# A change to a kernel

A Trainium2 kernel in raw Bass for eight cores. Each change is traced through the code before it is run; then its result is given, and at the end why.

## The inputs

From the reference program:

~~~python
D_MODEL = 1024
BATCH = 8
SEQ = 4096
DEPTH = 1
D_MIX = D_MODEL
D_A = D_MIX // 2
D_B = D_MIX - D_A
N_HEADS_A = 4
HEAD_DIM_A = D_A // N_HEADS_A
CHUNK = 128
POOL_WINDOWS = (2, 4, 8, 16)
N_POOL_GROUPS = len(POOL_WINDOWS)
POOL_GROUP_DIM = D_B // N_POOL_GROUPS
D_FF = 4 * D_MODEL
N_MOD = 6
EPS = 1e-6
def setup_inputs(seed: int = 0) -> dict:
    key = jax.random.key(seed)
    ks = jax.random.split(key, 20)
    f32 = jnp.float32
    nrm = lambda k, shape, scale: jax.random.normal(k, shape, f32) * scale
    return {
        "x": nrm(ks[0], (BATCH, SEQ, D_MODEL), 1.0),
        "c": nrm(ks[1], (BATCH, D_MODEL), 1.0),
        "w_ada": nrm(ks[2], (D_MODEL, N_MOD * D_MODEL), 0.5 * D_MODEL ** -0.5),
        "b_ada": nrm(ks[3], (N_MOD * D_MODEL,), 0.01),
        "norm1_pre": 1.0 + nrm(ks[4], (D_MODEL,), 0.02),
        "norm1_post": 1.0 + nrm(ks[5], (D_MODEL,), 0.02),
        "w_in": nrm(ks[6], (D_MODEL, 2 * D_A + D_B), D_MODEL ** -0.5),
        "w_spatial": nrm(ks[7], (N_HEADS_A, CHUNK, CHUNK), 0.5 * CHUNK ** -0.5),
        "b_spatial": 1.0 + nrm(ks[8], (N_HEADS_A, CHUNK), 0.02),
        "ln_v_gain": 1.0 + nrm(ks[9], (D_A,), 0.02),
        "ln_v_bias": nrm(ks[10], (D_A,), 0.02),
        "w_pool": nrm(ks[11], (N_POOL_GROUPS, POOL_GROUP_DIM, POOL_GROUP_DIM), POOL_GROUP_DIM ** -0.5),
        "b_pool": nrm(ks[12], (N_POOL_GROUPS, POOL_GROUP_DIM), 0.02),
        "pool_scale": 1.0 + nrm(ks[13], (D_B,), 0.02),
        "w_out": nrm(ks[14], (D_MIX, D_MODEL), D_MIX ** -0.5),
        "norm2_pre": 1.0 + nrm(ks[15], (D_MODEL,), 0.02),
        "norm2_post": 1.0 + nrm(ks[16], (D_MODEL,), 0.02),
        "w_fc1": nrm(ks[17], (DEPTH, D_MODEL, D_FF), D_MODEL ** -0.5)[0],
        "w_fc2": nrm(ks[18], (D_FF, D_MODEL), D_FF ** -0.5),
    }
~~~

## The kernel

This version passes the check below. Parts that the changes do not touch are left out, as marked.

~~~python
import contextlib
import numpy as np
import concourse.bass as bass
import concourse.mybir as mybir
from concourse.bass_utils import run_bass_kernel_spmd
F32 = mybir.dt.float32
BF16 = mybir.dt.bfloat16
I32 = mybir.dt.int32
AF = mybir.ActivationFunctionType
ALU = mybir.AluOpType
D = 1024
SEQ = 4096
T = 256
NJ = 32
EPS = 1e-6
C_C, C_N1, C_N2, C_LG, C_LB, C_BP, C_PS, C_RC, C_BA, C_BB = 0, 8, 16, 24, 28, 32, 36, 40, 104, 136
NCV = 40 + 64 + 32 + 4
G1, SH1, G2, SH2 = 32, 0, 40, 16
ADA = (4, 5, 6, 7, 0, 1, 2, 3, 8, 9, 10, 11)
NB = len(ADA)
LATE = (4, 3, 5)
CH_COL = {0: 0, 1: 8, 3: 16, 4: 24}
MB = (6, 7)
FB = (4, 5)
STEADY = {3: 3, 4: 4, 5: 5, 6: 6, 8: 8, 10: 10, 11: 11, 13: 13, 14: 14, 15: 15}
FIRST = {0: 4, 1: 5, 2: 6, 4: 8, 6: 10, 7: 11, 13: 13, 14: 14, 15: 15}
def stage(i, jp):
    return (FIRST if i == 0 else STEADY).get(jp, 0)
class Count:
    def __init__(self, sem):
        self.sem = sem
        self.n = 0
    def up(self, ins):
        self.n += 1
        ins.then_inc(self.sem, 1)
    def wait(self, e):
        e.wait_ge(self.sem, self.n)
SEMS = (
    "l_cv", "l_g1", "l_g2", "l_bt", "l_ws", "l_mk", "l_id", "l_wp", "l_win0", "l_win1", "l_wzT", "l_psb", "l_wout",
    "l_fc1_0", "l_fc1_1", "l_fc1_2", "l_fc1_3",
    "l_wa0", "l_wa1", "l_wa2", "l_wa3", "l_wa4", "l_wa5", "l_wa6", "l_wa7", "l_wa8", "l_wa9", "l_ba0", "l_ba1", "l_x0", "l_x1", "l_x2", "st_x0", "st_x1", "st_x2",
    "f2p0", "f2p1", "f2p2", "f2p3", "f2w0", "f2w1", "f2w2", "f2w3", "f2r0", "f2r1", "f2r2", "f2r3",
    "p_ada", "p_col", "p_red", "p_bt", "p_tr", "p_z", "p_u", "p_v", "p_sp", "p_fold", "p_o", "p_fc1", "p_fc2",
    "a_th", "a_wsp", "a_sq1", "a_sq2", "a_h1", "a_h2", "a_t1", "a_t2", "a_z", "a_u", "a_vg", "a_vq",
    "a_sqm", "a_relu", "a_sqf",
    "d_sc", "d_scb", "d_unit", "d_gb", "d_row", "d_gp", "d_mc", "d_wm", "d_bt", "d_step", "d_r1", "d_r2", "d_h1", "d_h2", "d_t1",
    "d_t2", "d_zc", "d_yb", "d_fold", "d_bb", "d_rm", "d_ssms", "d_ssfs", "d_rf", "d_rv", "d_vn", "d_evs", "d_gm", "d_res", "d_gf", "d_resf",
    "g_init", "g_ya", "g_hid",
)
def build(NT=16):
    S_ = NT * T
    nc = bass.Bass("TRN2", target_bir_lowering=False)
    def dt_in(name, shape):
        return nc.dram_tensor(name, shape, F32, kind="ExternalInput").ap()
    x_d = dt_in("x", [S_, D])
    cvec_d = dt_in("cvec", [128, NCV])
    n1pb_d = dt_in("n1pb", [128, D])
    n2pb_d = dt_in("n2pb", [128, D])
    bspb_d = dt_in("bspb", [128, 512])
    mask_d = dt_in("mask", [128, 512])
    wspT_d = dt_in("wspT", [128, 512])
    ident_d = dt_in("ident", [128, 128])
    wpool_d = dt_in("wpool", [128, 512])
    wzT_d = dt_in("wzT", [128, 4096])
    psb_d = dt_in("psb", [128, 512])
    bada_d = dt_in("bada", [1, 2048])
    wada_d = dt_in("wada", [128, 8 * 3072])
    wadb_d = dt_in("wadb", [128, 8 * 3072])
    win_d = dt_in("w_in", [128, 8 * 1024])
    wout_d = dt_in("w_out", [128, 8 * 1024])
    fc1_d = dt_in("w_fc1", [128, 4 * 8 * 1024])
    fc2_d = dt_in("w_fc2", [4096, D])
    out_d = nc.dram_tensor("out", [S_, D], F32, kind="ExternalOutput").ap()
    fc2s_d = nc.dram_tensor("fc2s", [4096, D], BF16, kind="Internal").ap()
    with contextlib.ExitStack() as st:
        def sb(name, shape, dt):
            return st.enter_context(nc.sbuf_tensor(name, shape, dt))
        w_in_sb = sb("w_in_sb", [128, 8, 1536], BF16)
        w_out_sb = sb("w_out_sb", [128, 8, 1024], BF16)
        fc1_sb = sb("fc1_sb", [128, 4, 8, 1024], BF16)
        fc2buf = sb("fc2buf", [128, 4, 2, 1024], BF16)
        wsp_sb = sb("wsp_sb", [128, 4, 128], BF16)
        wpool_sb = sb("wpool_sb", [128, 4, 128], BF16)
# ... lines 84 to 98 left out
        Z = sb("Z", [128, 4, 272], F32)
# ... lines 100 to 103 left out
        rl = sb("rl", [128, 2, 512], F32)
        hid = sb("hid", [128, 3, 512], BF16)
        ps = st.enter_context(nc.psum_tensor("ps", [128, 8, 512], F32))
        S = {n: st.enter_context(nc.semaphore(n)) for n in SEMS}
        def bank_bf(b):
            return ps[:, b, :].bitcast(BF16)
        def stg4(ti):
            return tmp[:, ti, :] if ti < 2 else vg[:, ti - 2, :]
        def xs(slot, s):
            return xb[:, slot, s * 1024:(s + 1) * 1024]
        top = [0]
        def smcol(n):
            a = top[0]
            top[0] += n
            assert top[0] <= 96
            return a
# ... lines 120 to 137 left out
        def home8(slot):
            if slot >= 8:
                return fc2buf[:, 2 * slot - 16:2 * slot - 14, :, :].rearrange("p a j n -> p (a j n)").bitcast(F32)
            return fc1_flat[:, slot * 4096:(slot + 1) * 4096].bitcast(F32)
        def wa_stage(n):
            return home8(n % 8).rearrange("p (k c) -> p k c", c=256)
        PAIR_HOME = ((4, 5, 6, 7), (0, 1, 2, 3), (8, 9, 2, 3))
        def unit(v, k):
            return home8(PAIR_HOME[v][k // 2])[:, (k % 2) * 1024:(k % 2 + 1) * 1024]
        def home_loads(slot, v, j):
            first = len([n for n in range(NB) if n % 8 == slot])
            return first + len([1 for a in range(3) for b in range(4) if (a, b) <= (v, j) and PAIR_HOME[a][b] == slot])
        def ada_bank(n):
            return (4, 5)[n % 2] if n < 10 else (2, 3)[n % 2]
        def is_gate(n):
            return ADA[n] // 4 == 2
        def rows_upto(n):
            return min(n, 8)
        def fc1_home(c):
            return (c + 2) % 4
        def rows2(dram, i):
            return dram[i * T:(i + 1) * T, :].rearrange("(s p) d -> p s d", p=128)
        def slab_rows(dram, q):
            return dram[q * 256:(q + 1) * 256, :].rearrange("(j p) n -> p j n", p=128)
        def wb_tile(q):
            return 1 + (q + q // 4) % 4
        def from_host(G):
            return G // 16 <= wb_tile(G % 16)
        def writes_back(G):
            return G >= 0 and G // 16 == wb_tile(G % 16)
        def slab_loads(G):
            same = range(G % 4, G + 1, 4)
            first = len([g for g in same if from_host(g)])
            return first, len(same) - first
        def slab_writes(G):
            return len([g for g in range(G % 4, G + 1, 4) if writes_back(g)])
        def slab_free(e, G):
            if G >= 4:
                e.wait_ge(S["p_fc2"], G - 3)
                if writes_back(G - 4):
                    e.wait_ge(S["f2w%d" % (G % 4)], 16 * slab_writes(G - 4))
        def sp_slab(e, G):
            if G >= 16 * NT or from_host(G):
                return
            q = G % 16
            slab_free(e, G)
            e.wait_ge(S["f2w%d" % (q % 4)], 16 * slab_writes(16 * wb_tile(q) + q))
            e.dma_start(out=fc2buf[:, G % 4, :, :], in_=slab_rows(fc2s_d, q)).then_inc(S["f2r%d" % (G % 4)], 16)
        def sp_write_back(e, G):
            if G >= 16 * NT or not writes_back(G):
                return
            e.wait_ge(S["f2p%d" % (G % 4)], 16 * slab_loads(G)[0])
            e.dma_start(out=slab_rows(fc2s_d, G % 16), in_=fc2buf[:, G % 4, :, :]).then_inc(S["f2w%d" % (G % 4)], 16)
        def sp_store(e, i, s):
            e.wait_ge(S["d_resf"], 4 * i + 2 * s + 2)
            at = i * T + s * 128
            e.dma_start(out=out_d[at:at + 128, :], in_=xs(i % 3, s)).then_inc(S["st_x%d" % (i % 3)], 16)
        def sp_x_load(e, i):
            if i >= 3:
                e.wait_ge(S["st_x%d" % (i % 3)], 32 * (i // 3))
            e.dma_start(out=xb[:, i % 3, :].rearrange("p (s d) -> p s d", s=2),
                        in_=rows2(x_d, i)).then_inc(S["l_x%d" % (i % 3)], 16)
        def sp_ada(e, n):
            if n >= 8:
                e.wait_ge(S["p_ada"], n - 7)
            e.dma_start(out=wa_stage(n), in_=wada_v[:, n, :, :]).then_inc(S["l_wa%d" % (n % 8)], 16)
        def sp_late(e, v, j):
            slot = PAIR_HOME[v][j]
            if v < 2:
                e.wait_ge(S["p_ada"], slot + 1 + (8 if v == 1 else 0))
            elif slot == 2:
                e.wait_ge(S["d_unit"], 15)
            elif slot == 3:
                e.wait_ge(S["p_red"], 2)
            e.dma_start(out=home8(slot), in_=wadb_v[:, v, j, :]).then_inc(S["l_wa%d" % slot], 16)
        def sync_program(e):
# ... lines 214 to 252 left out
            for sl in range(min(3, NT)):
                e.wait_ge(S["st_x%d" % sl], 32 * len(range(sl, NT, 3)))
        def pool_slab(e, G):
            if G >= 16 * NT or not from_host(G):
                return
            slab_free(e, G)
            if G < 4:
                e.wait_ge(S["d_unit"], 19 if G < 2 else 21)
            e.dma_start(out=fc2buf[:, G % 4, :, :], in_=slab_rows(fc2_d, G % 16)).then_inc(S["f2p%d" % (G % 4)], 16)
        def pool_fc1(e, c):
            if c % 2 == 0:
                e.wait_ge(S["d_unit"], 5 if c == 0 else 13)
            else:
                e.wait_ge(S["p_red"], c)
            e.dma_start(out=fc1_sb[:, fc1_home(c), :, :].rearrange("p k n -> p (k n)"),
                        in_=fc1_v[:, c, :]).then_inc(S["l_fc1_%d" % c], 16)
        def pool_mix(e, i, m):
            if m == 8:
                for s in range(2):
                    e.wait_ge(S["d_evs"], 2 * i + s + 1)
                    if s == 0:
                        e.wait_ge(S["a_u"], 2 * i + 2)
                        if i > 0:
                            e.wait_ge(S["p_o"], 4 * i)
                    e.tensor_tensor(out=yT[:, 0:4, s * 128:(s + 1) * 128], in0=tmpS[:, s, :, :],
                                    in1=ubf[:, :, s * 128:(s + 1) * 128], op=ALU.mult).then_inc(S["g_ya"], 1)
        def gpsimd_program(e):
# ... lines 280 to 283 left out
            e.dma_start(out=ident[:], in_=ident_d[:, :]).then_inc(S["l_id"], 16)
            e.wait_ge(S["p_ada"], 6)
            for hh in range(2):
                e.dma_start(out=w_in_sb[:, hh * 4:(hh + 1) * 4, 0:1024],
# ... lines 288 to 293 left out
            pool_slab(e, 1)
            for i in range(NT):
                for jp in range(16):
                    n = 16 * i + jp
                    e.wait_ge(S["a_relu"], n + 1)
                    if n >= 3:
                        e.wait_ge(S["p_fc2"], n - 2)
                    e.tensor_tensor(out=hid[:, jp % 3, :], in0=rl[:, jp % 2, :], in1=rl[:, jp % 2, :],
                                    op=ALU.mult).then_inc(S["g_hid"], 1)
                    if jp >= 2:
                        pool_slab(e, n + 2)
                    elif n == 1:
                        pool_slab(e, 2)
                        pool_slab(e, 3)
                        pool_fc1(e, 2)
                    if n == 3:
                        pool_fc1(e, 3)
                    if i + 1 < NT:
                        pool_mix(e, i + 1, stage(i, jp))
                pool_slab(e, 16 * i + 18)
                pool_slab(e, 16 * i + 19)
        def pe_transposes(e, n, act_h, dve_h, act_t, dve_t, i):
            for s in range(2):
                e.wait_ge(S[act_h] if s == 0 else S[dve_h], i + 1)
                if n == 1 and i > 0:
                    e.wait_ge(S["a_t2"] if s == 0 else S["d_t2"], i)
                if n == 2:
                    e.wait_ge(S["d_gm"], 4 * i + 4)
                for k in range(8):
                    ins = e.transpose(out=bank_bf(MB[s])[:, k * 128:(k + 1) * 128],
                                      in_=hbf[:, s, k * 128:(k + 1) * 128], identity=ident[:])
                ins.then_inc(S["p_tr"], 1)
        def pe_mix(e, i, m):
            hT = hP[:, i % 2]
            if m == 4:
                pe_transposes(e, 1, "a_h1", "d_h1", "a_t1", "d_t1", i)
            elif m == 5:
                e.wait_ge(S["a_t1"], i + 1)
                e.wait_ge(S["d_t1"], i + 1)
                for gp_ in range(2):
                    for gg in range(2):
                        g = gp_ * 2 + gg
                        for k in range(8):
                            ins = e.matmul(ps[:, MB[gp_], gg * T:(gg + 1) * T],
                                           lhsT=w_in_sb[:, k, 1024 + g * 128:1024 + (g + 1) * 128],
                                           rhs=hT[:, k, :], start=(k == 0), stop=(k == 7))
                    ins.then_inc(S["p_z"], 1)
            elif m == 6:
                for cp in range(2):
                    e.wait_ge(S["a_z"], 2 * i + cp + 1)
                    for cc in range(2):
                        c = cp * 2 + cc
                        for k in range(8):
                            ins = e.matmul(ps[:, MB[cp], cc * T:(cc + 1) * T], lhsT=w_in_sb[:, k, c * 128:(c + 1) * 128],
                                           rhs=hT[:, k, :], start=(k == 0), stop=(k == 7))
                    ins.then_inc(S["p_u"], 1)
                for s in range(2):
                    e.wait_ge(S["a_u"], 2 * i + s + 1)
                    for k in range(8):
                        ins = e.matmul(ps[:, MB[s], :], lhsT=hT[:, k, s * 128:(s + 1) * 128],
                                       rhs=w_in_sb[:, k, 512:1024], start=(k == 0), stop=(k == 7))
                    ins.then_inc(S["p_v"], 1)
            elif m == 8:
                for s in range(2):
                    e.wait_ge(S["d_vn"], 2 * i + s + 1)
                    e.wait_ge(S["a_vg"], 2 * i + s + 1)
                    for h in range(4):
                        ins = e.matmul(ps[:, MB[s], h * 128:(h + 1) * 128], lhsT=vn[:, s, h * 128:(h + 1) * 128],
                                       rhs=wsp_sb[:, h, :], start=True, stop=True)
                    ins.then_inc(S["p_sp"], 1)
            elif m in (10, 11):
                s = m - 10
                if s == 0:
                    e.wait_ge(S["g_ya"], 2 * i + 2)
                    e.wait_ge(S["d_yb"], 4 * i + 4)
                for hf in range(2):
                    if s == 1:
                        e.wait_ge(S["d_gm"], 4 * i + hf + 1)
                    for k in range(8):
                        ins = e.matmul(ps[:, MB[hf], :], lhsT=yT[:, k, s * 128:(s + 1) * 128],
                                       rhs=w_out_sb[:, k, hf * 512:(hf + 1) * 512], start=(k == 0), stop=(k == 7))
                    ins.then_inc(S["p_o"], 1)
            elif m == 15:
                pe_transposes(e, 2, "a_h2", "d_h2", "a_t2", "d_t2", i)
        def pe_fc2(e, i, jp):
            n = 16 * i + jp
            sl = n % 4
            e.wait_ge(S["g_hid"], n + 1)
            if from_host(n):
                e.wait_ge(S["f2p%d" % sl], 16 * slab_loads(n)[0])
            else:
                e.wait_ge(S["f2r%d" % sl], 16 * slab_loads(n)[1])
            if jp == 0 and i > 0:
                e.wait_ge(S["d_gf"], 4 * i)
            for jj in range(2):
                j = jp * 2 + jj
                for s in range(2):
                    for hf in range(2):
                        ins = e.matmul(ps[:, 2 * s + hf, :], lhsT=hid[:, jp % 3, jj * T + s * 128:jj * T + (s + 1) * 128],
                                       rhs=fc2buf[:, sl, jj, hf * 512:(hf + 1) * 512], start=(j == 0), stop=(j == NJ - 1))
            ins.then_inc(S["p_fc2"], 1)
        def pe_ada(e, n):
            bank = ada_bank(n)
            e.wait_ge(S["l_wa%d" % (n % 8)], 16 * (n // 8 + 1))
            if n >= 10:
                e.wait_ge(S["d_fold"], 32)
            elif n >= 2:
                e.wait_ge(S["d_row"], n - 1)
            if is_gate(n):
                at = (ADA[n] % 4) * 256
                for k in range(8):
                    e.matmul(ps[:, bank, 0:256], lhsT=scb[:, k, :], rhs=wa_stage(n)[:, k, :], start=(k == 0), stop=False)
                e.wait_ge(S["l_ba0"], 16)
                e.matmul(ps[:, bank, 0:256], lhsT=ones[0:1, :], rhs=bada_row[:, at:at + 256],
                         start=False, stop=True).then_inc(S["p_ada"], 1)
                return
            for k in range(8):
                ins = e.matmul(ps[0:1, bank, 0:256], lhsT=scv[:, k:k + 1], rhs=wa_stage(n)[:, k, :],
                               start=(k == 0), stop=(k == 7))
            ins.then_inc(S["p_ada"], 1)
        def pe_ada_col(e, n):
            b = ADA[n]
            row = rows_upto(n)
            e.wait_ge(S["d_row"], row + 1)
            col0 = CH_COL[b // 4] + (b % 4) * 2
            for q in range(2):
                ins = e.matmul(ps[:, 0, col0 + q:col0 + q + 1], lhsT=mrow[0:1, row % 2, q * 128:(q + 1) * 128],
                               rhs=ones[0:1, 0:1], start=True, stop=True)
            ins.then_inc(S["p_col"], 1)
        def pe_late(e, v):
            e.wait_ge(S["d_unit"], 8 * v + 8)
            acc = unit(v, 7)
            if v < 2:
                e.wait_ge(S["d_mc"], 1)
                col0 = CH_COL[LATE[v]]
                for j in range(8):
                    ins = e.matmul(ps[:, 0, col0 + j:col0 + j + 1], lhsT=acc[:, j * 128:(j + 1) * 128], rhs=ones[:, 0:1],
                                   start=True, stop=True)
            else:
                e.wait_ge(S["a_vg"], 4)
                for hf in range(2):
                    ins = e.matmul(ps[:, MB[hf], :], lhsT=ones[:, :], rhs=acc[:, hf * 512:(hf + 1) * 512],
                                   start=True, stop=True)
            ins.then_inc(S["p_red"], 1)
        def pe_fold(e, k):
            if k == 0:
                e.wait_ge(S["l_wzT"], 16)
                e.wait_ge(S["l_wp"], 16)
            if k >= 2:
                e.wait_ge(S["d_fold"], 4 * (k - 1))
            for g in range(4):
                ins = e.matmul(ps[:, 2 + k % 2, g * 128:(g + 1) * 128], lhsT=wzT[:, g, k * 128:(k + 1) * 128],
                               rhs=wpool_sb[:, g, :], start=True, stop=True)
            ins.then_inc(S["p_fold"], 1)
        FOLD_AT = {2: (0, 1, 2, 3), 3: (4, 5), 4: (6, 7)}
        def tensor_program(e):
# ... lines 450 to 457 left out
            e.wait_ge(S["d_wm"], 1)
            e.matmul(ps[:, 1, :], lhsT=ones[:, :], rhs=vg[:, 0, :], start=True, stop=True).then_inc(S["p_bt"], 1)
            pe_ada_col(e, 7)
            e.wait_ge(S["l_id"], 16)
# ... lines 462 to 474 left out
            pe_mix(e, 0, 10)
            pe_mix(e, 0, 11)
            pe_late(e, 0)
            pe_mix(e, 0, 15)
            pe_late(e, 1)
            for i in range(NT):
                h2T = hP[:, i % 2]
                for jp in range(16):
                    n = 16 * i + jp
                    if jp == 0:
                        e.wait_ge(S["a_t2"], i + 1)
                        e.wait_ge(S["d_t2"], i + 1)
                    if n >= 2:
                        e.wait_ge(S["a_relu"], n - 1)
                    elif n == 0:
                        e.wait_ge(S["d_mc"], 4)
                        e.wait_ge(S["d_gp"], 4)
                    if i == 0 and jp % 4 == 0:
                        e.wait_ge(S["l_fc1_%d" % (jp // 4)], 16)
                    for jj in range(2):
                        j = jp * 2 + jj
                        for k in range(8):
                            ins = e.matmul(ps[:, FB[jp % 2], jj * T:(jj + 1) * T], lhsT=fc1_sb[:, fc1_home(jp // 4), k, (j % 8) * 128:(j % 8 + 1) * 128],
                                           rhs=h2T[:, k, :], start=(k == 0), stop=(k == 7))
                    ins.then_inc(S["p_fc1"], 1)
                    if jp >= 2:
                        pe_fc2(e, i, jp - 2)
                    if n == 3:
                        pe_late(e, 2)
                    if n == 4:
                        e.wait_ge(S["d_gp"], 6)
                    if i + 1 < NT:
                        pe_mix(e, i + 1, stage(i, jp))
                pe_fc2(e, i, 14)
                pe_fc2(e, i, 15)
        def act_norm_h(e, i, r_ready, r_ap, done):
            e.wait_ge(S[r_ready], i + 1)
            if done == "a_h2" or i > 0:
                e.wait_ge(S["p_tr"], 4 * i + (2 if done == "a_h2" else 0))
            e.activation(out=hbf[:, 0, :], in_=xs(i % 3, 0), func=AF.Identity, scale=r_ap[:, 0:1]).then_inc(S[done], 1)
        def act_norm_t(e, i, n, gcol, shcol, done):
            e.wait_ge(S["p_tr"], 4 * i + 2 * n - 1)
            for k in range(8):
                ins = e.activation(out=hP[:, i % 2, k, 0:128], in_=bank_bf(MB[0])[:, k * 128:(k + 1) * 128],
                                   func=AF.Identity, scale=mc[:, gcol + k:gcol + k + 1], bias=mc[:, shcol + k:shcol + k + 1])
            ins.then_inc(S[done], 1)
        def act_mix(e, i, m):
            slot = i % 3
            if m == 1:
                e.wait_ge(S["l_x%d" % slot], 16 * (i // 3 + 1))
                for s in range(2):
                    if s == 1:
                        e.wait_ge(S["a_sq1"], 2 * i + 1)
                    e.activation(out=junk[:, 0:2, :].rearrange("p a c -> p (a c)"), in_=xs(slot, s), func=AF.Square,
                                 accum_out=sm[:, c_ss1 + s:c_ss1 + s + 1]).then_inc(S["a_sq1"], 1)
            elif m == 3:
                act_norm_h(e, i, "d_r1", r1, "a_h1")
            elif m == 4:
                act_norm_t(e, i, 1, G1, SH1, "a_t1")
            elif m == 5:
                if i > 0:
                    e.wait_ge(S["d_zc"], i)
                    e.wait_ge(S["d_yb"], 4 * i)
                for gp_ in range(2):
                    e.wait_ge(S["p_z"], 2 * i + gp_ + 1)
                    e.activation(out=Z[:, 2 * gp_:2 * gp_ + 2, 16:272],
                                 in_=ps[:, MB[gp_], :].rearrange("p (g t) -> p g t", g=2),
                                 func=AF.Identity).then_inc(S["a_z"], 1)
            elif m == 6:
                for cp in range(2):
                    e.wait_ge(S["p_u"], 2 * i + cp + 1)
                    if i > 0:
                        e.wait_ge(S["g_ya"], 2 * i)
                    e.activation(out=ubf[:, 2 * cp:2 * cp + 2, :].rearrange("p c t -> p (c t)"), in_=ps[:, MB[cp], :],
                                 func=AF.Gelu_apprx_tanh).then_inc(S["a_u"], 1)
                for s in range(2):
                    e.wait_ge(S["p_v"], 2 * i + s + 1)
                    if i == 0:
                        e.wait_ge(S["a_wsp"], 1)
                        e.wait_ge(S["p_bt"], 1)
                    elif s == 0:
                        e.wait_ge(S["d_res"], 4 * i)
                        if i > 1:
# ... lines 558 to 561 left out
                    e.activation(out=junk[:, 2 + s, :], in_=vg[:, s, :], func=AF.Square,
                                 accum_out=sm[:, c_vq + s:c_vq + s + 1]).then_inc(S["a_vq"], 1)
            elif m in (10, 11):
                s = m - 10
                for hf in range(2):
                    n = 4 * i + 2 * s + hf
                    e.wait_ge(S["p_o"], n + 1)
                    if s == 1 and hf == 0:
                        e.wait_ge(S["d_ssms"], 2 * i + 1)
                    e.activation(out=junk[:, 2 + hf, :], in_=ps[:, MB[hf], :], func=AF.Square,
                                 accum_out=sm[:, c_ssm + hf:c_ssm + hf + 1]).then_inc(S["a_sqm"], 1)
            elif m == 13:
                for s in range(2):
                    e.wait_ge(S["d_res"], 4 * i + 2 * s + 2)
                    if s == 1:
                        e.wait_ge(S["a_sq2"], 2 * i + 1)
                    elif i + 1 < NT:
                        e.wait_ge(S["a_sq1"], 2 * i + 4)
                    e.activation(out=junk[:, 0:2, :].rearrange("p a c -> p (a c)"), in_=xs(slot, s), func=AF.Square,
                                 accum_out=sm[:, c_ss2 + s:c_ss2 + s + 1]).then_inc(S["a_sq2"], 1)
            elif m == 14:
                act_norm_h(e, i, "d_r2", r2, "a_h2")
            elif m == 15:
                act_norm_t(e, i, 2, G2, SH2, "a_t2")
        def scalar_program(e):
            e.wait_ge(S["l_cv"], 16)
            e.activation(out=sm[:, c_th:c_th + 8], in_=cv[:, C_C:C_C + 8], func=AF.Tanh, scale=0.5).then_inc(S["a_th"], 1)
            e.wait_ge(S["g_init"], 2)
            act_mix(e, 0, 1)
            act_mix(e, 0, 3)
            e.wait_ge(S["d_wm"], 1)
            e.activation(out=wsp_sb[:].rearrange("p h t -> p (h t)"), in_=vg[:, 0, :],
                         func=AF.Identity).then_inc(S["a_wsp"], 1)
            e.wait_ge(S["d_mc"], 2)
            act_mix(e, 0, 4)
            act_mix(e, 0, 5)
            act_mix(e, 0, 6)
            act_mix(e, 0, 10)
            act_mix(e, 0, 11)
            act_mix(e, 1, 1)
            act_mix(e, 0, 13)
            act_mix(e, 0, 14)
            e.wait_ge(S["d_mc"], 4)
            act_mix(e, 0, 15)
            act_mix(e, 1, 3)
            for i in range(NT):
                for jp in range(16):
                    n = 16 * i + jp
                    e.wait_ge(S["p_fc1"], n + 1)
                    if n >= 2:
                        e.wait_ge(S["g_hid"], n - 1)
                    e.activation(out=rl[:, jp % 2, :], in_=ps[:, FB[jp % 2], :], func=AF.Relu).then_inc(S["a_relu"], 1)
                    if i + 1 < NT:
                        act_mix(e, i + 1, stage(i, jp))
                    if jp == 12 and i + 2 < NT:
                        act_mix(e, i + 2, 1)
                e.wait_ge(S["p_fc2"], 16 * i + 16)
                if i > 0:
                    e.wait_ge(S["d_ssfs"], i)
                for b_ in range(4):
                    if b_ >= 2:
                        e.wait_ge(S["a_sqf"], 4 * i + b_ - 1)
                    elif i + 1 < NT:
                        e.wait_ge(S["a_sqm"], 4 * (i + 1) + 3 + b_)
                    e.activation(out=junk[:, 2 + b_ % 2, :], in_=ps[:, b_, :], func=AF.Square,
                                 accum_out=sm[:, c_ssf + b_:c_ssf + b_ + 1]).then_inc(S["a_sqf"], 1)
        def dve_rstd(e, step, src, c0, n, inv_d, ready):
            vv, r = sm[:, c0:c0 + n], sm[:, c0 + n:c0 + 2 * n]
            t, u = sm[:, c0 + 2 * n:c0 + 3 * n], sm[:, c0 + 3 * n:c0 + 4 * n]
            step.up(e.tensor_scalar(out=vv, in0=src, scalar1=inv_d, scalar2=EPS, op0=ALU.mult, op1=ALU.add))
            step.wait(e)
            step.up(e.tensor_scalar(out=r.bitcast(I32), in0=vv.bitcast(I32), scalar1=-0.5, scalar2=1597463007.0,
                                    op0=ALU.mult, op1=ALU.add))
            for it in range(2):
                step.wait(e)
                step.up(e.tensor_tensor(out=t, in0=r, in1=r, op=ALU.mult))
                step.wait(e)
                step.up(e.scalar_tensor_tensor(out=u, in0=t, scalar=-0.5, in1=vv, op0=ALU.mult, op1=ALU.mult))
                step.wait(e)
                ins = e.scalar_tensor_tensor(out=r, in0=u, scalar=1.5, in1=r, op0=ALU.add, op1=ALU.mult)
                if it == 0:
                    step.up(ins)
                else:
                    ins.then_inc(S[ready], 1)
        def dve_norm_h(e, i, r_ready, r_ap, done):
            e.wait_ge(S[r_ready], i + 1)
            if done == "d_h2" or i > 0:
                e.wait_ge(S["p_tr"], 4 * i + (2 if done == "d_h2" else 0))
            e.tensor_scalar(out=hbf[:, 1, :], in0=xs(i % 3, 1), scalar1=r_ap[:, 1:2], scalar2=None,
                            op0=ALU.mult).then_inc(S[done], 1)
        def dve_norm_t(e, i, n, gcol, shcol, done):
            e.wait_ge(S["p_tr"], 4 * i + 2 * n)
            for k in range(8):
                ins = e.tensor_scalar(out=hP[:, i % 2, k, 128:256], in0=bank_bf(MB[1])[:, k * 128:(k + 1) * 128],
                                      scalar1=mc[:, gcol + k:gcol + k + 1], scalar2=mc[:, shcol + k:shcol + k + 1],
                                      op0=ALU.mult, op1=ALU.add)
            ins.then_inc(S[done], 1)
        def dve_pooling(e, step, i, g):
# ... lines 660 to 662 left out
            src = Z[:, g, :]
            e.wait_ge(S["a_z"], 2 * i + (1 if g < 2 else 2))
            if g > 0:
                e.wait_ge(S["d_yb"], 4 * i + g)
            for k in range(m):
# ... lines 668 to 671 left out
                if k < m - 1:
                    step.up(e.tensor_tensor(out=dst[:, lo:272], in0=src[:, lo:272], in1=src[:, lo - sh:272 - sh],
                                            op=ALU.add))
                else:
                    step.up(e.scalar_tensor_tensor(out=dst[:, lo:272], in0=src[:, lo:272], scalar=bias,
                                                   in1=src[:, lo - sh:272 - sh], op0=ALU.add, op1=ALU.add))
                src = dst
            step.wait(e)
            if i > 0:
                e.wait_ge(S["p_o"], 4 * i)
            ins = e.scalar_tensor_tensor(out=yT[:, 4 + g, :], in0=Z[:, g, 16:272], scalar=-1.0 * w, in1=src[:, 16:272],
                                         op0=ALU.mult, op1=ALU.add)
# ... lines 684 to 696 left out
        def dve_mix(e, step, i, m):
            slot = i % 3
            if m == 1:
                e.wait_ge(S["a_sq1"], 2 * i + 2)
                dve_rstd(e, step, sm[:, c_ss1:c_ss1 + 2], k_1, 2, 1.0 / D, "d_r1")
            elif m == 3:
                dve_norm_h(e, i, "d_r1", r1, "d_h1")
            elif m == 4:
                dve_norm_t(e, i, 1, G1, SH1, "d_t1")
            elif m == 5:
                if i > 0:
                    e.wait_ge(S["d_yb"], 4 * i)
                    e.tensor_copy(out=Z[:, :, 0:16], in_=Z[:, :, 256:272]).then_inc(S["d_zc"], 1)
                    e.wait_ge(S["d_zc"], i)
            elif m == 6:
                for g in range(4):
                    dve_pooling(e, step, i, g)
# ... lines 714 to 725 left out
                for s in range(2):
                    if i > 0:
                        e.wait_ge(S["p_sp"], 2 * i)
                    e.tensor_scalar(out=vn[:, s, :], in0=vg[:, s, :], scalar1=sm[:, c_mean + s:c_mean + s + 1],
                                    scalar2=rv[:, s:s + 1], op0=ALU.subtract, op1=ALU.mult).then_inc(S["d_vn"], 1)
            elif m == 8:
                for s in range(2):
                    e.wait_ge(S["p_sp"], 2 * i + s + 1)
                    if i > 0:
                        e.wait_ge(S["g_ya"], 2 * i + s - 1)
# ... lines 736 to 739 left out
                    ins.then_inc(S["d_evs"], 1)
            elif m in (10, 11):
                s = m - 10
                for hf in range(2):
                    ti = 2 * s + hf
                    e.wait_ge(S["a_sqm"], 4 * i + ti + 1)
                    if ti == 0 and i > 0:
                        e.wait_ge(S["d_res"], 4 * i)
                        if i > 1:
# ... lines 749 to 773 left out
        def dve_ada(e, n):
            e.wait_ge(S["p_ada"], n + 1)
            if is_gate(n):
                cols = slice((ADA[n] % 4) * 256, (ADA[n] % 4) * 256 + 256)
                e.wait_ge(S["l_g1"], 16)
                e.tensor_tensor(out=gp1[:, cols], in0=ps[:, ada_bank(n), 0:256], in1=gp1[:, cols],
                                op=ALU.mult).then_inc(S["d_gp"], 1)
                return
            row = rows_upto(n)
            if row >= 2:
                e.wait_ge(S["p_col"], row - 1)
            e.tensor_copy(out=mrow[0:1, row % 2, :], in_=ps[0:1, ada_bank(n), 0:256]).then_inc(S["d_row"], 1)
        def dve_late(e, v, ks):
            for k in ks:
# ... lines 788 to 793 left out
                e.wait_ge(S["d_unit"], 8 * v + k)
                if v == 2 and k == 1:
                    e.wait_ge(S["d_gb"], 1)
                e.scalar_tensor_tensor(out=unit(v, k), in0=unit(v, k), scalar=scv[:, k:k + 1],
                                       in1=unit(v, k - 1), op0=ALU.mult, op1=ALU.add).then_inc(S["d_unit"], 1)
        def dve_gate2_bias(e):
            e.wait_ge(S["l_ba1"], 16)
            e.wait_ge(S["d_unit"], 17)
            e.tensor_tensor(out=unit(2, 0)[0:1, :], in0=unit(2, 0)[0:1, :], in1=bada_row2, op=ALU.add).then_inc(S["d_gb"], 1)
        def dve_gate2(e):
            e.wait_ge(S["l_g2"], 16)
            e.wait_ge(S["p_red"], 3)
            for hf in range(2):
                cols = slice(hf * 512, (hf + 1) * 512)
                e.tensor_tensor(out=gp2[:, cols], in0=ps[:, MB[hf], :], in1=gp2[:, cols], op=ALU.mult).then_inc(S["d_gp"], 1)
        def dve_fold(e, k):
            if k == 0:
                e.wait_ge(S["l_psb"], 16)
            e.wait_ge(S["p_fold"], k + 1)
            for g in range(4):
                e.scalar_tensor_tensor(out=w_in_sb[:, k, 1024 + g * 128:1024 + (g + 1) * 128],
                                       in0=ps[:, 2 + k % 2, g * 128:(g + 1) * 128], scalar=1.0 / (2 << g),
                                       in1=tmpS[:, 0, g, :], op0=ALU.mult, op1=ALU.mult).then_inc(S["d_fold"], 1)
        def dve_modulation(e, half):
            a = 16 * half
            nrm = C_N1 if half == 0 else C_N2
            e.wait_ge(S["p_col"] if half == 0 else S["p_red"], 8 if half == 0 else 2)
            e.tensor_tensor(out=mc[:, a:a + 16], in0=ps[:, 0, a:a + 16], in1=cv[:, C_BA + a:C_BA + a + 16],
                            op=ALU.add).then_inc(S["d_mc"], 1)
            e.wait_ge(S["d_mc"], 2 * half + 1)
            e.scalar_tensor_tensor(out=mc[:, 32 + 8 * half:40 + 8 * half], in0=mc[:, a + 8:a + 16], scalar=1.0,
                                   in1=cv[:, nrm:nrm + 8], op0=ALU.add, op1=ALU.mult).then_inc(S["d_mc"], 1)
        def vector_program(e):
# ... lines 827 to 851 left out
            dve_mix(e, step, 0, 4)
            e.wait_ge(S["p_bt"], 1)
            e.wait_ge(S["l_bt"], 16)
            e.tensor_tensor(out=cv[:, C_BB:C_BB + 4], in0=cv[:, C_BP:C_BP + 4], in1=cv[:, C_PS:C_PS + 4],
# ... lines 856 to 861 left out
            e.wait_ge(S["d_bt"], 1)
            e.wait_ge(S["d_bb"], 1)
            e.wait_ge(S["d_fold"], 32)
            dve_mix(e, step, 0, 6)
            for n in range(8, 11):
                dve_ada(e, n)
            dve_mix(e, step, 0, 8)
            dve_ada(e, 11)
            e.wait_ge(S["d_gp"], 4)
            dve_mix(e, step, 0, 10)
            dve_mix(e, step, 0, 11)
            dve_late(e, 0, range(8))
            dve_mix(e, step, 1, 1)
            dve_mix(e, step, 0, 13)
            dve_mix(e, step, 0, 14)
            dve_late(e, 1, range(8))
            dve_modulation(e, 1)
            e.wait_ge(S["d_mc"], 4)
            dve_mix(e, step, 0, 15)
            dve_mix(e, step, 1, 3)
            dve_late(e, 2, range(1))
            dve_gate2_bias(e)
            dve_late(e, 2, range(1, 4))
            for i in range(NT):
                for jp in range(16):
                    if i + 1 < NT:
                        dve_mix(e, step, i + 1, stage(i, jp))
                    if i == 0 and jp == 1:
                        dve_late(e, 2, range(4, 8))
                    if i == 0 and jp == 3:
                        dve_gate2(e)
                    if jp == 14 and i + 2 < NT:
                        dve_mix(e, step, i + 2, 1)
                for b_ in range(4):
                    e.wait_ge(S["a_sqf"], 4 * i + b_ + 1)
                    if b_ == 0 and i == 0:
                        e.wait_ge(S["d_gp"], 6)
                    if b_ == 0:
                        e.wait_ge(S["d_res"], 4 * min(i + 2, NT))
                        if i > 0:
                            e.wait_ge(S["d_resf"], 4 * i)
                    hf = b_ % 2
                    e.tensor_tensor(out=stg4(b_), in0=ps[:, b_, :], in1=gp2[:, hf * 512:(hf + 1) * 512],
                                    op=ALU.mult).then_inc(S["d_gf"], 1)
                ssf = sm[:, c_ssf:c_ssf + 4].rearrange("p (s h) -> p s h", h=2)
                e.tensor_tensor(out=sm[:, c_ssfs:c_ssfs + 2], in0=ssf[:, :, 0], in1=ssf[:, :, 1],
                                op=ALU.add).then_inc(S["d_ssfs"], 1)
                e.wait_ge(S["d_ssfs"], i + 1)
                dve_rstd(e, step, sm[:, c_ssfs:c_ssfs + 2], k_f, 2, 1.0 / D, "d_rf")
                e.wait_ge(S["d_rf"], i + 1)
                for b_ in range(4):
                    s, hf = divmod(b_, 2)
                    xh = xs(i % 3, s)[:, hf * 512:(hf + 1) * 512]
                    e.wait_ge(S["d_gf"], 4 * i + b_ + 1)
                    e.scalar_tensor_tensor(out=xh, in0=stg4(b_), scalar=rf[:, s:s + 1], in1=xh,
                                           op0=ALU.mult, op1=ALU.add).then_inc(S["d_resf"], 1)
        with nc.Block() as block:
            @block.tensor
            def _(e):
                tensor_program(e)
            @block.scalar
            def _(e):
                scalar_program(e)
            @block.vector
            def _(e):
                vector_program(e)
            @block.gpsimd
            def _(e):
                gpsimd_program(e)
            @block.sync
            def _(e):
                sync_program(e)
    return nc
def _host_inputs(inputs, NT=16):
    f = lambda a: np.ascontiguousarray(np.asarray(a, dtype=np.float32))
    S = NT * T
    x = f(inputs["x"])
    c = f(inputs["c"])
    pmaj = lambda w: np.ascontiguousarray(f(w).reshape(8, 128, -1).transpose(1, 0, 2).reshape(128, -1))
    col = lambda v, n: np.ascontiguousarray(f(v).reshape(n, 128).T)
    rc = np.zeros((4, 16), np.float32)
    for g in range(4):
        w = 2 << g
        for t in range(16):
            rc[g, t] = w / min(t + 1, w)
    shared = {
        "n1pb": np.ascontiguousarray(np.broadcast_to(f(inputs["norm1_post"])[None, :], (128, D))),
        "n2pb": np.ascontiguousarray(np.broadcast_to(f(inputs["norm2_post"])[None, :], (128, D))),
        "bspb": np.ascontiguousarray(np.broadcast_to(f(inputs["b_spatial"]).reshape(1, 512), (128, 512))),
        "mask": np.ascontiguousarray(np.tile(np.triu(np.ones((128, 128), np.float32)), (1, 4))),
# ... lines 952 to 982 left out
def kernel(**inputs):
    in_maps = _host_inputs(inputs, 16)
    nc = build(16)
    res = run_bass_kernel_spmd(nc, in_maps, core_ids=list(range(len(in_maps))))
    return np.stack([np.asarray(r["out"], dtype=np.float32) for r in res.results], axis=0)
~~~

## The check

Each version is built for the chip and then run in the instruction-level simulator with its race detector on. The run must end, and the outputs must be finite and agree with the reference within bounds. A version can fail by a data race, a semaphore race, a deadlock, NaN or inf, wrong values, a read of memory that it has not written, or a refusal by the build. The simulator fills memory that was never written with NaN and refuses most reads of bytes that still belong to an earlier tile. The race detector takes semaphore waits and drains, with what follows from them, as order. Queue order serves between TensorE's matmuls and transposes, except in the row-tile case below; on another engine it does not order a compute instruction's write after an earlier compute instruction's read, whatever the distance. It also counts as data races, when nothing orders them, two engines on one PSUM bank and 32-partition quadrant, reads included; two matmuls from different row tiles of one tiling mode into one bank and quadrant; and two Pool instructions in which different Q7 cores both read or both write the same 16 partitions, the cores being counted from each operand's start partition. A wait on an engine's compute instruction covers its earlier compute instructions. Most reads of SBUF or PSUM bytes last written under another tensor's name are refused, padding included.

## Change 1, to the kernel above

~~~diff
--- before.py
+++ after.py
@@ -40,7 +40,7 @@
     "l_fc1_0", "l_fc1_1", "l_fc1_2", "l_fc1_3",
     "l_wa0", "l_wa1", "l_wa2", "l_wa3", "l_wa4", "l_wa5", "l_wa6", "l_wa7", "l_wa8", "l_wa9", "l_ba0", "l_ba1", "l_x0", "l_x1", "l_x2", "st_x0", "st_x1", "st_x2",
     "f2p0", "f2p1", "f2p2", "f2p3", "f2w0", "f2w1", "f2w2", "f2w3", "f2r0", "f2r1", "f2r2", "f2r3",
-    "p_ada", "p_col", "p_red", "p_bt", "p_tr", "p_z", "p_u", "p_v", "p_sp", "p_fold", "p_o", "p_fc1", "p_fc2",
+    "p_ada", "p_col", "p_red", "p_bt", "p_tr", "p_z", "p_u", "p_v", "p_sp", "p_fold", "p_o", "p_fc1", "p_fc2", "p_last",
     "a_th", "a_wsp", "a_sq1", "a_sq2", "a_h1", "a_h2", "a_t1", "a_t2", "a_z", "a_u", "a_vg", "a_vq",
     "a_sqm", "a_relu", "a_sqf",
     "d_sc", "d_scb", "d_unit", "d_gb", "d_row", "d_gp", "d_mc", "d_wm", "d_bt", "d_step", "d_r1", "d_r2", "d_h1", "d_h2", "d_t1",
@@ -392,6 +392,23 @@
                         ins = e.matmul(ps[:, 2 * s + hf, :], lhsT=hid[:, jp % 3, jj * T + s * 128:jj * T + (s + 1) * 128],
                                        rhs=fc2buf[:, sl, jj, hf * 512:(hf + 1) * 512], start=(j == 0), stop=(j == NJ - 1))
             ins.then_inc(S["p_fc2"], 1)
+        def pe_last_fc2(e):
+            for s in range(2):
+                for jp in (14, 15):
+                    n = 16 * (NT - 1) + jp
+                    sl = n % 4
+                    if s == 0:
+                        e.wait_ge(S["g_hid"], n + 1)
+                        e.wait_ge(S["f2r%d" % sl], 16 * slab_loads(n)[1])
+                    for jj in range(2):
+                        for hf in range(2):
+                            ins = e.matmul(ps[:, 2 * s + hf, :], lhsT=hid[:, jp % 3, jj * T + s * 128:jj * T + (s + 1) * 128],
+                                           rhs=fc2buf[:, sl, jj, hf * 512:(hf + 1) * 512], start=False,
+                                           stop=(jp == 15 and jj == 1))
+                    if s == 1:
+                        ins.then_inc(S["p_fc2"], 1)
+                if s == 0:
+                    ins.then_inc(S["p_last"], 1)
         def pe_ada(e, n):
             bank = ada_bank(n)
             e.wait_ge(S["l_wa%d" % (n % 8)], 16 * (n // 8 + 1))
@@ -505,8 +522,10 @@
                         e.wait_ge(S["d_gp"], 6)
                     if i + 1 < NT:
                         pe_mix(e, i + 1, stage(i, jp))
-                pe_fc2(e, i, 14)
-                pe_fc2(e, i, 15)
+                if i + 1 < NT:
+                    pe_fc2(e, i, 14)
+                    pe_fc2(e, i, 15)
+            pe_last_fc2(e)
         def act_norm_h(e, i, r_ready, r_ap, done):
             e.wait_ge(S[r_ready], i + 1)
             if done == "a_h2" or i > 0:
@@ -615,11 +634,16 @@
                         act_mix(e, i + 1, stage(i, jp))
                     if jp == 12 and i + 2 < NT:
                         act_mix(e, i + 2, 1)
-                e.wait_ge(S["p_fc2"], 16 * i + 16)
+                if i + 1 < NT:
+                    e.wait_ge(S["p_fc2"], 16 * i + 16)
+                else:
+                    e.wait_ge(S["p_last"], 1)
                 if i > 0:
                     e.wait_ge(S["d_ssfs"], i)
                 for b_ in range(4):
                     if b_ >= 2:
+                        if i + 1 == NT:
+                            e.wait_ge(S["p_fc2"], 16 * NT)
                         e.wait_ge(S["a_sqf"], 4 * i + b_ - 1)
                     elif i + 1 < NT:
                         e.wait_ge(S["a_sqm"], 4 * (i + 1) + 3 + b_)
@@ -893,7 +917,12 @@
                     if jp == 14 and i + 2 < NT:
                         dve_mix(e, step, i + 2, 1)
                 for b_ in range(4):
-                    e.wait_ge(S["a_sqf"], 4 * i + b_ + 1)
+                    if i + 1 < NT:
+                        e.wait_ge(S["a_sqf"], 4 * i + b_ + 1)
+                    elif b_ < 2:
+                        e.wait_ge(S["p_last"], 1)
+                    else:
+                        e.wait_ge(S["p_fc2"], 16 * NT)
                     if b_ == 0 and i == 0:
                         e.wait_ge(S["d_gp"], 6)
                     if b_ == 0:
@@ -903,6 +932,7 @@
                     hf = b_ % 2
                     e.tensor_tensor(out=stg4(b_), in0=ps[:, b_, :], in1=gp2[:, hf * 512:(hf + 1) * 512],
                                     op=ALU.mult).then_inc(S["d_gf"], 1)
+                e.wait_ge(S["a_sqf"], 4 * i + 4)
                 ssf = sm[:, c_ssf:c_ssf + 4].rearrange("p (s h) -> p s h", h=2)
                 e.tensor_tensor(out=sm[:, c_ssfs:c_ssfs + 2], in0=ssf[:, :, 0], in1=ssf[:, :, 1],
                                 op=ALU.add).then_inc(S["d_ssfs"], 1)
~~~

### Trace

1. The hunks, in order.
 - SEMS gains `"p_last"`, one more semaphore.
 - `pe_last_fc2` is new. It runs fc2 for jp 14 and 15 of the last tile, with s outermost. It writes `ps` banks 0 to 3, reads `hid` and `fc2buf`, and raises `p_last` once and `p_fc2` twice.
 - `tensor_program` skips `pe_fc2(e, i, 14)` and `pe_fc2(e, i, 15)` on the last tile and calls `pe_last_fc2(e)` after the loop.
 - `scalar_program`: the tail Squares of the last tile wait for `p_last` 1 ahead of b_ 0 and 1, and for `p_fc2` 256 ahead of b_ 2 and 3.
 - `vector_program`: the last tile's `stg4` multiplies wait for `p_last` or `p_fc2` in place of `a_sqf`.
 - `vector_program`: `e.wait_ge(S["a_sqf"], 4 * i + 4)` is added before the `ssf` sum.

2. Semaphore name and count. Every name in SEMS is created by `S = {n: st.enter_context(nc.semaphore(n)) for n in SEMS}`. The printed tuple has under 256 names, and the Trainium skill's overview gives 256 hardware semaphores per NeuronCore, of which some are reserved. `p_last` has one producer, one increment, and waits only for 1. That is closed.

3. `pe_last_fc2` with NT = 16: n = 254 and 255, sl = 2 and 3. For jp 14 the hid slot is 14 % 3 = 2, and for jp 15 it is 0.
 - The code always waits for `f2r`, which is right only if neither slab comes from the host. `from_host(254)` tests 254 // 16 = 15 <= `wb_tile(14)` = 1 + (14 + 3) % 4 = 2, which is false. For 255, `wb_tile(15)` = 1 + (15 + 3) % 4 = 3, and 15 <= 3 is false. So both slabs arrive through `f2r2` and `f2r3`, and `16 * slab_loads(n)[1]` is the same count that `pe_fc2` would wait for.
 - The s = 1 pass waits for nothing new, but both slabs were waited for in the s = 0 pass on the same queue. Covered.

4. Could `hid` or `fc2buf` be overwritten between the two passes? Pool writes hid for n = 255 into slot 0 after `p_fc2` 253, which means that the reader of n = 252 (jp 12, slot 0) is done. No further hid writes follow in the last tile. `pool_slab` and `sp_slab` return for `G >= 16 * NT`, so no slab load replaces 254 or 255. The bytes stay put.

5. Could `p_fc2` counts deadlock?
 - In the loop at i = 15, jp = 2 to 15 issue fc2 for jp 0 to 13, which brings `p_fc2` to 240 + 14 = 254. The s = 1 pass of `pe_last_fc2` adds one at jp 14 and one at jp 15, giving 256 = 16 * NT.
 - Pool at n = 254 and 255 needs `p_fc2` 252 and 253, both available from the loop. `g_hid` 255 and 256 need `a_relu` 255 and 256, which need `p_fc1` 256. All of that precedes `pe_last_fc2` on the PE queue and asks nothing from the tail. There is no cycle.

6. Accumulation. `start=False` in `pe_last_fc2` continues groups begun at j == 0 in `pe_fc2` of jp 0, and the order per bank is j = 28, 29, 30, 31. `stop` is set at jp 15, jj 1, that is j = 31. Between jp 13 and jp 14 no mix work of a next tile runs, since i + 1 < NT is false. Banks 0 to 3 hold only these sums. The values would match.

7. Does `p_last` 1 cover bank 0? With s = 0 the last matmul is jp 15, jj 1, hf 1 on bank 1, and it carries the increment. The bank 0 matmul just ahead of it is earlier on the same engine. The Trainium skill's page on TensorE says that MATMULs start and complete in program order, so both banks are final. PE then writes banks 2 and 3 in the s = 1 pass, while readers are on banks 0 and 1. These are different banks, so TensorE does not conflict with those readers.

8. The readers of bank 0 on the last tile.
 - ACT: `e.wait_ge(S["p_last"], 1)`, then `e.wait_ge(S["d_ssfs"], 15)`, then `in_=ps[:, b_, :]` with b_ = 0, an ACTIVATE Square that increments `a_sqf` to 61.
 - DVE: for b_ = 0, `i + 1 < NT` is false and `b_ < 2` is true, so `e.wait_ge(S["p_last"], 1)`. Then come `d_res` 4 * min(17, 16) = 64 and `d_resf` 60, and `e.tensor_tensor(out=stg4(b_), in0=ps[:, b_, :], ...)`.
 
 Before, DVE waited for `a_sqf` 61, which put its read after ACT's. Is another line ordering them now?

9. Test of each wait. `d_ssfs` 15 is raised by DVE in tile 14, and puts tile 14's sum ahead of ACT's bank 0 read; it says nothing of tile 15's multiply. `d_res` 64 and `d_resf` 60 are DVE's own counts, raised by work whose ACT inputs are earlier than the tail Squares. `p_last` comes from PE and is met by both engines at once. The new `a_sqf` 64 wait stands after all four multiplies. In the other direction, ACT waits for no `d_gf`: only PE and DVE wait for that in the printed lines. So neither order holds between the two bank 0 reads.

10. Bank 1 is the same: ACT b_ = 1 and DVE b_ = 1 both need only `p_last`. For banks 2 and 3 ACT waits for `p_fc2` 256 and `a_sqf` 61 or 62, and DVE only for `p_fc2` 256; again both read one bank on all 128 partitions with no order. The Trainium skill's page on PSUM says that a ScalarE read with a VectorE read on one bank and quadrant raises `PSUM_COLLISION`, and that colliding reads mostly return wrong data. The check counts this as a data race, reads included.

11. A middle tile, i = 7: the DVE branch is `a_sqf` 28 + b_ + 1, so ACT's read of that bank is over first. The fault exists only at i = 15.

12. The remaining places. The `ssf` sum waits for `a_sqf` 64, so all four accumulator columns are written. `stg4` targets `tmp` and `vg`; the `d_res` 64 wait still precedes their writes on DVE, and ACT's Squares of `vg` are far upstream of it. Operands are those of the old lines, so all are legal. Unprinted lines of `act_mix`, `dve_mix` and `tensor_program` do not touch these tail waits.

13. Weighing. PE order, counts, slots and accumulation hold. The removed wait on `a_sqf` was what kept VectorE off a bank that ScalarE reads; on the last tile both are released by the same semaphore on banks 0 to 3. No deadlock or wrong-slot fault precedes it. The expected first failure is a data race report, a PSUM bank conflict on bank 0 between the Square and the `gp2` multiply.

Verdict before the run: it fails with a data race (chance of passing: 4 in 100).

### Result

The version failed with a data race.

~~~text
PsumBankConflict: PSUM bank conflict (core 0): DVE READ(ps) and the earlier Activation READ(ps) both use PSUM bank 0, partitions 0-31, and nothing orders them: the earlier instruction is Activation instruction #863 and engine DVE is only synchronized with Activation instructions through #862.
Prior Instruction I-11978 : ACT Activation out=[dt.bfloat16@junk_set+1024:[[2048, 128], [1, 512]], dt.float32@sm_set+41:[[96, 128], [1, 1]]] in=[dt.float32@ps_set:[[4096, 128], [1, 512]], 0, 1, 0] func=ActivationFunctionType.Square  update:S[a_sqf]++1
Current Instruction I-15850 : DVE TensorTensor out=[dt.float32@tmp_set:[[1024, 128], [1, 512]]] in=[dt.float32@ps_set:[[4096, 128], [1, 512]], dt.float32@gp2_set:[[1024, 128], [1, 512]]] op=AluOpType.mult  update:S[d_gf]++1
~~~

## Trying a fix

Steps 8 to 10 found it. Activation #863, `a_sqf`, reads bank 0; DVE's `gp2` multiply, `d_gf`, reads it synchronized only through #862. The new `p_last`/`p_fc2` branch set it off. Restoring the per-bank `a_sqf` wait orders all four pairs and keeps the split at `p_last`.

~~~diff
--- before.py
+++ after.py
@@ -918,10 +918,5 @@
                         dve_mix(e, step, i + 2, 1)
                 for b_ in range(4):
-                    if i + 1 < NT:
-                        e.wait_ge(S["a_sqf"], 4 * i + b_ + 1)
-                    elif b_ < 2:
-                        e.wait_ge(S["p_last"], 1)
-                    else:
-                        e.wait_ge(S["p_fc2"], 16 * NT)
+                    e.wait_ge(S["a_sqf"], 4 * i + b_ + 1)
                     if b_ == 0 and i == 0:
                         e.wait_ge(S["d_gp"], 6)
~~~

On the last tile DVE waits for `a_sqf` 61 to 64, one per bank, so each multiply follows the Square of its bank. Those Squares follow `p_last` or `p_fc2` 256, so PE's sums are final too. ACT waits for no `d_gf`, so no cycle arises. `d_ssfs` 15 still protects the reused `junk` and `c_ssf` columns. The remaining risk is an order that the old full wait on `p_fc2` supplied in a left-out line. Chance of passing: 94 in 100.

The patched version passed the check.

The run confirms that one `a_sqf` wait per bank closes the reported pair, and it shows no second fault. The patched version was not run on a chip. The patch cures the fault: PE's split at `p_last` and ACT's early Squares stay, but DVE gives up its own early start on `p_last` and `p_fc2`. The added `a_sqf` wait ahead of the `ssf` sum is now redundant. A `d_gf` wait ahead of ACT's Squares could order a pair the other way.

## Why change 1 failed

Two engines on one PSUM bank and quadrant, reads included, must be ordered. A semaphore that releases both readers after the producer gives no order between them. Before change 1, DVE's wait for `a_sqf` did so. By the measurement that step 10 cites, a chip's results would be harmed wherever the two reads overlap.

The trace in hindsight. The forecast made before the run of change 1 was right, and for the right cause. Steps 8 and 9 decided it: they list the waits ahead of the two bank 0 reads and find that none orders them. Step 10's conflicts on banks 1 to 3 are not in the message, which names bank 0 alone; the patched version orders all of them. Step 12's remark that unprinted lines leave the tail waits alone rested on left-out lines. The patched version leaves `pe_last_fc2` unchanged and passes, so steps 3 to 7 on its slots, counts and accumulation stand in the simulator.

To carry over. When a wait on another reader's semaphore is replaced by a wait on the producer's, check whether the old wait also kept two engines off one PSUM bank: accesses of two engines to the same bank and quadrant, reads included, need an order between them.
